# A change to a kernel

A Trainium2 kernel in raw Bass. Each change is traced through the code before it is run; then its result is given, and at the end why.

## The inputs

From the reference program:

~~~python
D_MODEL = 2048
BATCH = 1
SEQ = 256
DEPTH = 1
DEC_BATCH = 8
DEC_SEQ = 1
PAST_LEN = 2048
PAGE_SIZE = 128
HEAD_DIM = 128
N_HEADS = D_MODEL // HEAD_DIM
N_HEADS_SB = N_HEADS // 4
N_HEADS_MEM = 4
N_HEADS_DIL = N_HEADS - N_HEADS_SB - N_HEADS_MEM
W_DIL = N_HEADS_DIL * HEAD_DIM
W_SB = N_HEADS_SB * HEAD_DIM
W_MEM = N_HEADS_MEM * HEAD_DIM
PROJ_W = 3 * W_DIL + 3 * W_SB + W_MEM
DIL_PATTERNS = ((128, 1), (512, 4), (2048, 16))
WIN_MAX = max(w for w, _ in DIL_PATTERNS)
N_MEM = 256
D_FF = ((8 * D_MODEL // 3 + 255) // 256) * 256
ROPE_THETA = 10000.0
RMS_EPS = 1e-6
HALF_STEP = 0.5
Q_BLOCK = 128
ATTN_SCALE = HEAD_DIM ** -0.5
SB_BIAS_INIT = -6.0
POOL_NUM, POOL_DEN = 5, 4
kernel_name = 'hymba_dilated_stickbreak_memory_decoder_step'
~~~

The reference program's inputs, by name, type and shape:

~~~text
x_prompt: float32 [1, 256, 2048]
x_sample: float32 [8, 1, 2048]
mem_prompt: float32 [1, 256, 2048]
cache_win_k: float32 [1, 8, 2048, 8, 128]
cache_win_v: float32 [1, 8, 2048, 8, 128]
cache_sb_k: float32 [1, 160, 128, 4, 128]
cache_sb_v: float32 [1, 160, 128, 4, 128]
cache_mem_k: float32 [1, 8, 256, 4, 128]
cache_mem_v: float32 [1, 8, 256, 4, 128]
page_table: int32 [8, 16]
g_ffn1_pre: float32 [1, 2048]
w_ffn1_gu: float32 [1, 2048, 11264]
w_ffn1_down: float32 [1, 5632, 2048]
g_ffn1_post: float32 [1, 2048]
g_mix_pre: float32 [1, 2048]
w_in: float32 [1, 2048, 5120]
sb_bias: float32 [1, 4]
g_mem: float32 [1, 2048]
w_mem_kv: float32 [1, 2048, 1024]
g_out_a: float32 [1, 1024]
g_out_b: float32 [1, 512]
g_out_m: float32 [1, 512]
w_out: float32 [1, 2048, 2048]
g_mix_post: float32 [1, 2048]
g_ffn2_pre: float32 [1, 2048]
w_ffn2_gu: float32 [1, 2048, 11264]
w_ffn2_down: float32 [1, 5632, 2048]
g_ffn2_post: float32 [1, 2048]
~~~

## The kernel

This version passes the check below. Parts that the changes do not touch are left out, as marked.

~~~python
from contextlib import ExitStack
import numpy as np
import concourse.bass as bass
from concourse import mybir
F32 = mybir.dt.float32
F32R = mybir.dt.float32r
I32 = mybir.dt.int32
ACT = mybir.ActivationFunctionType
ALU = mybir.AluOpType
AX = mybir.AxisListType
P = 128
D_MODEL = 2048
SEQ = 256
DEC = 8
TOK = SEQ + DEC
KT = D_MODEL // P
D_FF = 5632
FF_STEPS = D_FF // 512
# ... lines 19 to 22 left out
H_WIN, H_SB, H_MEM = 8, 4, 4
HEADS = H_WIN + H_SB + H_MEM
W_WIN, W_SB, W_MEM = H_WIN * HD, H_SB * HD, H_MEM * HD
N_MEM = 256
SCALE = HD ** -0.5
EPS = 1e-6
FAR = -1e30
RAW_SLOTS = 4
UNIT_SLOTS = 4
AHEAD = 3
CH_MEM = 0
CH_FFN1 = CH_MEM + 8
CH_IN = CH_FFN1 + 12 * FF_STEPS
CH_OUT = CH_IN + 40
# ... lines 37 to 39 left out
IN_GROUPS = [0, 1, 6, 9, 2, 3, 7, 4, 5, 8]
KB, VA = 8, 12
WIN_PARTS = [(1920, 1, 128), (0, 16, 96), (1536, 4, 96)]
TILES_B = PAGES // 2 + 3 + 1
# ... lines 44 to 60 left out
def share(i, part=None):
    at = (0, SHARE) if part is None else ((0, 3), (3, 5), (5, SHARE))[part]
    return range(min(SHARE * i + at[0], V_TILES), min(SHARE * i + at[1], V_TILES))
def decoder_step(nc, x_prompt, x_sample, mem_prompt, win_k, win_v, sb_k, sb_v, mem_k, mem_v, page_table,
                 gains, w_gu, w_down, w_in, sb_bias, w_mem_kv, w_out, consts, outs):
    (y_prompt, y_sample, nwk_p, nwv_p, nsk_p, nsv_p, nmk_p, nmv_p, nwk_s, nwv_s, nsk_s, nsv_s) = outs
    with ExitStack() as ctx:
# ... lines 68 to 75 left out
        raw = sb("raw", [P, RAW_SLOTS, 4, 512])
        wh = sb("wh", [P, UNIT_SLOTS, 2, 512], F32R)
        wl = sb("wl", [P, UNIT_SLOTS, 2, 512], F32R)
        with ExitStack() as part:
            k_cache = sb("k_cache", [P, K_SLOTS, 1024], F32, part)
        with ExitStack() as part:
            weights = sb("weights", [P, 2 * TILES_B, DEC, 8], F32R, part)
# ... lines 83 to 87 left out
        G = sb("G", [P, P])
        ident = sb("ident", [P, P])
        ones = sb("ones", [P, P])
# ... lines 91 to 96 left out
        eps = sb("eps", [P, 2])
        r_out = sb("r_out", [P, TOK])
        bias = sb("bias", [P, H_SB])
        pages = sb("pages", [1, DEC * PAGES], I32)
        root = sb("root", [P, TOK])
# ... lines 102 to 104 left out
        acc = sb("acc", [P, 3, TOK])
        with ExitStack() as part:
            xh = sb("xh", [P, KT, TOK], F32R, part)
            xl = sb("xl", [P, KT, TOK], F32R, part)
# ... lines 109 to 160 left out
        ps = [ctx.enter_context(nc.psum_tensor(f"ps{i}", [P, 512], F32)) for i in range(8)]
# ... lines 162 to 164 left out
        w_loaded = [sem(f"w_loaded{i}") for i in range(RAW_SLOTS)]
        hi_made, lo_made, unit_used = sem("hi_made"), sem("lo_made"), sem("unit_used")
        first_loaded, const_loaded, rows_loaded, mem_loaded = sem("first_loaded"), sem("const_loaded"), sem("rows_loaded"), sem("mem_loaded")
# ... lines 168 to 170 left out
        NORMS = ["mem", "ffn1", "post1", "mix", "out_a", "out_b", "out_m", "postm", "ffn2", "post2"]
        PREPS = ["mem", "ffn1", "mix", "out", "ffn2"]
        squared = {s: sem(f"squared_{s}") for s in NORMS}
        summed = sem("summed")
        rooted = sem("rooted")
        r_ready = sem("r_ready")
        x_ready = {s: sem(f"x_ready_{s}") for s in ("mix", "out", "ffn2", "end")}
        xh_ready = {s: sem(f"xh_ready_{s}") for s in PREPS}
        xl_ready = {s: sem(f"xl_ready_{s}") for s in PREPS}
        g_done, u_done, d_done = ([sem(f"{n}_done{l}") for l in range(2)] for n in "gud")
# ... lines 181 to 183 left out
        memp_done, memp_read = sem("memp_done"), sem("memp_read")
        mem_turned, mem_rows_made = sem("mem_turned"), sem("mem_rows_made")
        in_done, in_read = sem("in_done"), sem("in_read")
        out_done, out_read = sem("out_done"), sem("out_read")
# ... lines 188 to 196 left out
        sq_made = {s: sem(f"sq_made_{s}") for s in ("post1", "mix", "postm", "ffn2", "post2")}
# ... lines 198 to 212 left out
        scored, s_free, a_made, e_made, p_made, b_done, c_made, pt_made, o_done, o_read = (
            sem(n) for n in ("scored", "s_free", "a_made", "e_made", "p_made", "b_done", "c_made", "pt_made",
                             "o_done", "o_read"))
        y_turned, y_rows_made = sem("y_turned"), [sem(f"y_rows_made{i}") for i in range(2)]
        r_heads = (r_pre, r_post, r_out)
        def nth(name):
# ... lines 219 to 224 stand in the diff
            return ap.rearrange("p (b h) -> p b h", h=n)
        def heads_first(ap):
            return ap.rearrange("p h b -> p b h")
        def over_heads(t, n):
            return t[:].rearrange("p (a t) -> p a t", a=1).to_broadcast([P, n, TOK])
        def take_rows(eng, r):
            t, q = r % 3, r // 3
            dst = out_rows[:, t] if t < 2 else out_rows_s
            dst, src = dst[:, 512 * q:512 * q + 512], ps[r % 8][0:P if t < 2 else DEC, :]
            eng.wait_ge(y_turned, r + 1)
            if r % 2 == 0:
                eng.activation(dst, src, ACT.Copy).then_inc(y_rows_made[0], 1)
            else:
                eng.tensor_copy(dst, src).then_inc(y_rows_made[1], 1)
        block = ctx.enter_context(nc.Block())
        @block.sync
        def _(sp):
            def load_const(tile, src):
                sp.dma_start(tile, src).then_inc(const_loaded, 16)
            def load_chunk(n, slot, src, first=False):
# ... lines 245 to 257 stand in the diff
            load_const(tri[:], consts["tri"])
            load_const(cosT[:], consts["cos"])
            load_const(sinT[:], consts["sin"])
            load_const(win_count[:], consts["win_count"])
            load_const(sb_mask[:], consts["sb_mask"])
            load_const(part_count[:], consts["part_count"])
# ... lines 264 to 270 stand in the diff
                def gate_up(i, n):
                    for half in range(2):
                        for c in range(4):
                            load_chunk(n + 4 * half + c, c,
                                       wgu[:, 4 * c:4 * c + 4, bass.ds(i * 512 + half * D_FF, 512)])
# ... lines 276 to 282 stand in the diff
                        gate_up(i + a, i * 12 + (base - 4 + 12 * a))
                        down(i + (a - 1), i * 12 + (base + 4 + 12 * a))
                down(FF_STEPS - 1, base + 12 * FF_STEPS - 4)
            ffn(0, CH_FFN1)
            win_ = w_in[0].rearrange("(k p) n -> p k n", p=P)
# ... lines 288 to 293 stand in the diff
                    src, col = wout, g - 10
                load_chunk(CH_IN + n, c, src[:, 4 * c:4 * c + 4, 512 * col:512 * col + 512])
            def load_tile(b, k, dst, done, pool, window, memory):
                if k < PAGES // 2:
                    for j in range(2):
                        page = sp.value_load(pages[0:1, bass.ds(b * PAGES + (2 * k + j), 1)])
                        sp.dma_start(dst[:, 512 * j:512 * j + 512],
                                     pool[0][bass.ds(page, 1)].rearrange("a p h d -> p (a h d)")
                                     ).then_inc(done, 16)
                elif k < TILES_B - 1:
                    at, step, n = WIN_PARTS[k - PAGES // 2]
                    src = window[0][bass.ds(b, 1)][:, at:at + step * (n - 1) + 1:step]
                    sp.dma_start(dst[0:n], src.rearrange("a p h d -> p (a h d)")).then_inc(done, 32)
                else:
                    src = memory[0][bass.ds(b, 1)].rearrange("a (t p) h d -> p (a t) (h d)", p=P)
                    sp.dma_start(dst.rearrange("p (t n) -> p t n", t=2), src).then_inc(done, 32)
# ... lines 310 to 315 left out
            sp.wait_ge(squared["mix"], KT)
            sp.wait_ge(xl_ready["mix"], KT)
            sp.dma_start(x_park, xT[:].rearrange("p k t -> p (k t)")).then_inc(x_parked, 16)
            sp.wait_ge(const_loaded, 16 * 8)
            for n in range(12, 16):
                load_in(n)
            sp.wait_ge(x_parked, 16)
# ... lines 323 to 326 left out
            sp.wait_ge(q_stored, 16)
# ... lines 328 to 357 left out
            sp.wait_ge(v_weighed, V_TILES)
            for n in range(42, 45):
                load_in(n)
            sp.dma_start(xT[:].rearrange("p k t -> p (k t)"), x_park).then_inc(x_back, 16)
# ... lines 362 to 364 left out
            for r in range(12):
                t, q = r % 3, r // 3
                sp.wait_ge(y_rows_made[r % 2], r // 2 + 1)
                if t < 2:
                    dst, src = y_prompt[0, P * t:P * t + P, 512 * q:512 * q + 512], out_rows[:, t]
                else:
                    dst, src = y_sample[:, 0, 512 * q:512 * q + 512], out_rows_s
                sp.dma_start(dst, src[:, 512 * q:512 * q + 512]).then_inc(y_stored, 16)
            sp.wait_ge(y_stored, 16 * 12)
        @block.tensor
        def _(pe):
            def unit(v, slot, rh, rl, k0, bank, width, first, last, done=None, guard=None):
                pe.wait_ge(lo_made, v + 1)
                for j in range(4):
                    if first and guard is not None:
                        guard(j)
                    out = ps[bank + j][:, 0:width]
                    for kk in range(2):
                        w_hi = wh[:, slot, kk, P * j:P * j + P]
                        w_lo = wl[:, slot, kk, P * j:P * j + P]
                        pe.matmul(out, w_hi, rh(k0 + kk), start=first and kk == 0, stop=False)
                        pe.matmul(out, w_hi, rl(k0 + kk), start=False, stop=False)
                        mm = pe.matmul(out, w_lo, rh(k0 + kk), start=False, stop=last and kk == 1)
                    if last and j < 3:
                        mm.then_inc(done, 1)
                mm.then_inc(unit_used, 1)
            def group(v, width, bank, done, guard, ready=None):
                for c in range(8):
                    if ready is not None:
# ... lines 394 to 399 stand in the diff
                          ).then_inc(summed, 1)
            pe.wait_ge(first_loaded, 16 * 3)
            pe.transpose(ps[7][:, 0:P], gain_rows[:], ident[:]).then_inc(gains_turned, 1)
            pe.wait_ge(mem_loaded, 32)
            for k in range(KT):
                if k >= 4:
                    pe.wait_ge(turn_read, k - 3)
                for t in range(2):
# ... lines 408 to 419 stand in the diff
                    pe.wait_ge(turn_read, KT + k - 3)
                out = ps[4 + k % 4]
# ... lines 422 to 426 left out
            for i, src in enumerate((memkT, memvT)):
# ... lines 428 to 431 left out
            def ffn(l, base, name, guard_g, guard_u, bank_free):
                u0 = unit_of(base)
                def gate_up(s, v):
                    def g_guard(j):
                        pe.wait_ge(g_read[l], (s - 1) * 4 + (j + 1))
                        pe.wait_ge(y_added[l], s * 16 + (j + 1 - 8))
                    def u_guard(j):
                        pe.wait_ge(u_read[l], (s - 1) * 4 + (j + 1))
                        pe.wait_ge(y_added[l], s * 16 + (j + 1 - 4))
                    group(v, TOK, 0, g_done[l], g_guard)
                    group(v + 8, TOK, 4, u_done[l], u_guard)
                def down(i, par, v, end=False):
                    def guard(q, j):
                        if q >= 2:
                            pe.wait_ge(y_added[l], i * 16 + (16 + 4 * (q - 2) + j + 1))
                        elif end:
                            pe.wait_ge(y_added[l], i * 16 + (8 + 4 * q + j + 1))
                        else:
                            pe.wait_ge((g_read[l], u_read[l])[q], i * 4 + (4 + j + 1))
                    pe.wait_ge(hl_made[l], i * 4 + 4)
                    for q in range(4):
                        for c in range(2):
# ... lines 454 to 464 stand in the diff
                        v = i * 24 + (u0 - 8 + 24 * a)
                        gate_up(i + a, v)
                        down(i + (a - 1), a % 2, v + 16)
                down(FF_STEPS - 1, (FF_STEPS - 1) % 2, u0 - 8 + 24 * FF_STEPS, end=True)
                pe.wait_ge(y_added[l], 16 + 16 * FF_STEPS)
                sum_partitions(("post1", "post2")[l], 0)
            def wait_one(j, s, n):
                if j == 0:
                    pe.wait_ge(s, n)
            ffn(0, CH_FFN1, "ffn1", lambda j: wait_one(j, mem_rows_made, 4), lambda j: None,
                lambda: pe.wait_ge(turn_read, 2 * KT))
            u_in = unit_of(CH_IN)
# ... lines 477 to 488 stand in the diff
            pe.wait_ge(in_read, 16)
            for b in range(4):
# ... lines 491 to 493 left out
            in_group(5, 1, lambda j: pe.wait_ge(q_s_made, j + 1))
# ... lines 495 to 500 left out
            for r in range(18):
# ... lines 502 to 504 left out
                for h in range(4):
                    src = kv[:, 4 * grp + h]
# ... lines 507 to 512 left out
            pe.matmul(ps[6][:, 0:64], ones[:], small[:, 0, 0:64], start=True, stop=True).then_inc(new_score, 1)
# ... lines 514 to 517 left out
            pe.matmul(ps[5][:, 0:512 - page], ones[:], soft[:, page:512], start=False, stop=True,
                      skip_group_check=True).then_inc(s_rem, 1)
# ... lines 520 to 573 left out
            def weigh_values(tile):
# ... lines 575 to 577 left out
                for j in range(2):
                    number, first, last = sum_of(tile, j)
# ... lines 580 to 600 left out
            weigh(HEADS - 1)
            pe.wait_ge(sum_taken, 4 * DEC)
            pe.wait_ge(o_joined, 1)
            for h in range(HEADS):
                mm = pe.transpose(ps[5][:, DEC * h:DEC * h + DEC], o_rows[:, 0, HD * h:HD * h + HD],
                                  ident[0:DEC, 0:DEC])
            mm.then_inc(o_turned, 1)
            pe.wait_ge(sample_sq, 3)
# ... lines 609 to 623 stand in the diff
            pe.wait_ge(rooted, nth("post2"))
            for r in range(12):
                t, q = r % 3, r // 3
# ... lines 627 to 630 left out
                for k in range(4):
                    src = xT[:, 4 * q + k]
# ... lines 633 to 638 left out
        def _(act):
            def split(c, i=0, per=24):
                if isinstance(i, int):
                    c, i = i * per + c, 0
                    if c >= unit_of(CH_END):
                        return
                raw_slot = (c // 2) % RAW_SLOTS
                if c % 2 == 0:
# ... lines 647 to 653 stand in the diff
                src = qT if name == "out" else xT
                width = N_MEM if name == "mem" else TOK
                scale = 1.0 if gain is None else G[:, gain + k:gain + k + 1]
                act.activation(xh[:, k, 0:width], src[:, k, 0:width], ACT.Copy, scale=scale
                               ).then_inc(xh_ready[name], 1)
            def take_root(name, bank, size, before, half=False, width=TOK):
                act.wait_ge(summed, nth(name))
                if before is not None:
                    act.wait_ge(r_ready, nth(before))
# ... lines 663 to 668 stand in the diff
                if k >= 2:
                    act.wait_ge(squared[name], k - 1)
                act.activation(sq[:, k % 2], src[:, k], ACT.Square).then_inc(sq_made[name], 1)
            def squares_behind(name, c):
                if c >= 1:
                    for k in (2 * c - 2, 2 * c - 1):
                        square(name, k, xT)
            act.wait_ge(eps_ready, 2)
            act.wait_ge(gains_ready, 1)
            for c in range(AHEAD):
                split(c)
# ... lines 680 to 689 stand in the diff
                act.activation(dst, ps[i][:], ACT.Copy).then_inc(mem_rows_made, 1)
            def ffn(l, base, name, ready, ready_n, gain, before):
                u0 = unit_of(base)
# ... lines 693 to 696 left out
                def upper_h(s, par):
                    for j in range(4):
                        act.wait_ge(u_read[l], s * 4 + (j + 1))
                        act.activation(hh[:, par, j], hidden[:, j], ACT.Copy).then_inc(hh_made[l], 1)
# ... lines 701 to 715 stand in the diff
                    for a in range(2):
                        at = u0 - 8 + 24 * a + AHEAD
                        for c in range(8):
                            split(at + c, i)
                        silu(i + a)
                        for c in range(8, 16):
                            split(at + c, i)
# ... lines 723 to 726 left out
                for q in range(4):
                    for c in range(2):
                        split(u0 - 8 + 24 * FF_STEPS + 2 * q + c + AHEAD)
                    if q >= 1:
                        for k in range(4 * q - 4, 4 * q):
                            square(post, k, y, y_added[l], 16 * FF_STEPS + k + 1)
                for k in range(12, 16):
                    square(post, k, y, y_added[l], 16 * FF_STEPS + k + 1)
                take_root(("post1", "post2")[l], 0, D_MODEL, name, half=True)
            act.wait_ge(xl_ready["mem"], KT)
            act.wait_ge(unit_used, 16)
            ffn(0, CH_FFN1, "ffn1", turn_read, KT, G_PRE1, "mem")
            u_in = unit_of(CH_IN)
# ... lines 740 to 750 stand in the diff
                    if j < 3:
                        act.wait_ge(in_done, g * 3 + (j + 1))
                    else:
                        act.wait_ge(unit_used, g * 8 + (u_in + 8))
                    act.activation(kv[:, bass.ds(g * 4 + (j - 16), 1)].rearrange("p a t -> p (a t)"),
                                   ps[4 * par + j][:, 0:TOK], ACT.Copy).then_inc(in_read, 1)
            for c in range(32, 40):
                split(u_in + c + AHEAD)
            act.wait_ge(in_read, 16)
            take_kv(4, 0)
            for b in range(4):
                act.wait_ge(q_turned, b + 1)
                act.activation(q_s[:, 512 * b:512 * b + 512], ps[4 + b][0:DEC, :], ACT.Copy).then_inc(q_s_made, 1)
# ... lines 764 to 772 left out
            for r in range(18):
                grp, t = r // 3, r % 3
                act.wait_ge(kv_turned, r + 1)
                if grp < 3 or t == 2:
# ... lines 777 to 780 left out
                    act.activation(rows[0:n, slot], ps[r % 4][0:n, :], ACT.Copy).then_inc(kv_rows_made, 1)
# ... lines 782 to 806 left out
            def exps(i):
                nonlocal steps
                h, par = i, i % 2
                if is_sb(h):
                    act.wait_ge(scored, i + 1)
                    act.wait_ge(b_done, i)
                    act.activation(zt[:], ps[par][:], ACT.Identity, scale=SCALE,
                                   bias=bias[:, h - H_WIN:h - H_WIN + 1]).then_inc(s_free, 1)
# ... lines 815 to 823 left out
                for t in range(2):
# ... lines 825 to 829 left out
                    else:
                        ins = act.activation(sm[:, par, t], ps[par][:, SEQ * t:SEQ * t + SEQ], ACT.Exp,
                                             scale=SCALE, bias=shift, accum_out=mx[:, par, 4 + t:5 + t])
                        if t == 1:
                            ins.then_inc(e_made, 1)
            def turned_weights(i):
                par = i % 2
# ... lines 837 to 866 left out
            act.activation(weights[:, 0:PAGES, :, 0:4], zsb[:], ACT.Copy).then_inc(weight_hi, 1)
            act.wait_ge(p_ready, 3)
            for c in range(3):
                act.activation(weights[:, PAGES + 2 * c:PAGES + 2 * c + 2, :, 0:4],
                               zw[:, :, c].rearrange("p b (a h) -> p a b h", a=2), ACT.Copy).then_inc(weight_hi, 1)
# ... lines 872 to 894 left out
            for i, (name, n) in enumerate((("out_a", W_WIN), ("out_b", W_SB), ("out_m", W_MEM))):
                act.wait_ge(summed, nth(name))
                act.wait_ge(banks_open, 1)
                act.activation(r_heads[i][:], ps[i][:, 0:TOK], ACT.Sqrt, scale=1.0 / n, bias=eps[:, 0:1]
                               ).then_inc(rooted, 1)
            u_out = unit_of(CH_OUT)
            for slot in range(2):
                act.wait_ge(rows_stored[slot], 16 * 6)
# ... lines 903 to 914 stand in the diff
            take_root("postm", 0, D_MODEL, "out_m")
            ffn(1, CH_FFN2, "ffn2", x_ready["ffn2"], 0, G_PRE2, "postm")
# ... lines 917 to 919 left out
        def _(dve):
# ... lines 921 to 927 left out
            def split(c, i=0, per=24):
                if isinstance(i, int):
                    c, i = i * per + c, 0
# ... lines 931 to 938 stand in the diff
                src = qT if name == "out" else xT
                width = N_MEM if name == "mem" else TOK
                up = xh[:, k, 0:width].bitcast(F32)
                if gain is None:
                    dve.tensor_tensor(xl[:, k, 0:width], src[:, k, 0:width], up, ALU.subtract
                                      ).then_inc(xl_ready[name], 1)
                else:
                    dve.scalar_tensor_tensor(out=xl[:, k, 0:width], in0=src[:, k, 0:width],
                                             scalar=G[:, gain + k:gain + k + 1], in1=up,
                                             op0=ALU.mult, op1=ALU.subtract).then_inc(xl_ready[name], 1)
            def invert(name, dst, width=TOK):
                dve.wait_ge(rooted, nth(name))
                dve.reciprocal(dst[:, 0:width], root[:, 0:width]).then_inc(r_ready, 1)
            def block_ready(j, done, group, last_unit):
                if j < 3:
                    dve.wait_ge(done, group * 3 + (j + 1))
                else:
                    dve.wait_ge(unit_used, last_unit + 1)
            dve.memset(eps[:, 0:1], EPS).then_inc(eps_ready, 1)
            dve.memset(eps[:, 1:2], 4 * EPS).then_inc(eps_ready, 1)
            dve.wait_ge(gains_turned, 1)
            dve.tensor_copy(G[:], ps[7][:, 0:P]).then_inc(gains_ready, 1)
            for k in range(KT):
                dve.wait_ge(turned, k + 1)
                dve.tensor_copy(xT[:, k, 0:N_MEM], ps[k % 4][:, 0:N_MEM]).then_inc(turn_read, 1)
            dve.wait_ge(gains_ready, 1)
            for c in range(AHEAD):
                split(c)
# ... lines 967 to 981 stand in the diff
                                  ).then_inc(memp_read, 1)
            dve.wait_ge(squared["mem"], KT)
            for k in range(KT):
                dve.wait_ge(turned, KT + k + 1)
# ... lines 986 to 991 left out
                                                 ).then_inc(y_scaled[name], 1)
            def ffn(l, base, name, gain, post_gain, then, bring_in=None):
# ... lines 994 to 1000 stand in the diff
                        dve.wait_ge(hh_made[l], s * 4 + (j + 1))
                        dve.tensor_tensor(hl[:, par, j], hidden[:, j], hh[:, par, j].bitcast(F32), ALU.subtract
                                          ).then_inc(hl_made[l], 1)
                    for j in range(4):
                        block_ready(j, u_done[l], s, v + 15)
# ... lines 1006 to 1018 left out
                if bring_in is not None:
                    bring_in(0)
                    bring_in(1)
                for c in range(8):
                    if bring_in is not None:
# ... lines 1024 to 1037 stand in the diff
                    for a in range(2):
                        at = u0 - 8 + 24 * a
                        v = i * 24 + at
                        for c in range(8):
                            split(at + c + AHEAD, i)
                        take_gate(i + a, v)
                        for c in range(8, 16):
                            split(at + c + AHEAD, i)
# ... lines 1046 to 1056 left out
                dve.wait_ge(r_ready, nth(then))
            ffn(0, CH_FFN1, "ffn1", G_PRE1, G_POST1, "post1")
            u_in = unit_of(CH_IN)
            update_pair("mix", 0, G_POST1)
            update_pair("mix", 1, G_POST1)
            for c in range(8):
# ... lines 1063 to 1079 stand in the diff
                    if 16 + 8 * a + c + AHEAD < 32:
                        split(u_in + 16 + 8 * a + c + AHEAD)
                take_projection(2, a, qT, 8 + 4 * a)
# ... lines 1083 to 1198 left out
            def first_pass(i):
                par = i % 2
# ... lines 1201 to 1227 left out
            def second_pass(i):
                par = i % 2
# ... lines 1230 to 1291 left out
            dve.wait_ge(o_read, HEADS)
            def normed(c):
                if c in (0, H_WIN // 2, (H_WIN + H_SB) // 2):
                    a = 0 if c == 0 else 1 if c == H_WIN // 2 else 2
                    dve.wait_ge(rooted, nth("out_a") + a)
                    dve.reciprocal(r_heads[a][:], r_heads[a][:]).then_inc(r_ready, 1)
                    dve.wait_ge(r_ready, nth("out_a") + a)
# ... lines 1299 to 1304 left out
            u_out = unit_of(CH_OUT)
            dve.wait_ge(lo_made, u_out + AHEAD)
            normed(0)
            normed(1)
            for c in range(8):
# ... lines 1310 to 1322 stand in the diff
            ffn(1, CH_FFN2, "ffn2", G_PRE2, G_POST2, "post2", lambda c: update_pair("ffn2", c, G_POSTM))
            for c in range(8):
                update_pair("end", c, G_POST2)
# ... lines 1326 to 1328 left out
        def _(pool):
# ... lines 1330 to 1335 left out
            def squares(name, src, tiles, ready, a=0, width=TOK, before=None):
                if before is not None:
                    pool.wait_ge(summed, nth(before))
                for n, k in enumerate(tiles):
                    ready(k)
                    x = src[:, k, 0:width]
                    if n == 0:
                        pool.tensor_tensor(acc[:, a, 0:width], x, x, ALU.mult).then_inc(squared[name], 1)
                        continue
                    settled(pool.tensor_tensor(sq[:, k % 2, 0:width], x, x, ALU.mult))
                    pool.wait_ge(squared[name], n)
                    pool.tensor_tensor(acc[:, a, 0:width], acc[:, a, 0:width], sq[:, k % 2, 0:width], ALU.add
                                       ).then_inc(squared[name], 1)
                pool.wait_ge(squared[name], len(tiles))
            def add_square(name, k, before):
                if k == 0:
                    pool.wait_ge(summed, nth(before))
                pool.wait_ge(sq_made[name], k + 1)
                if k == 0:
                    pool.tensor_copy(acc[:, 0], sq[:, 0]).then_inc(squared[name], 1)
                else:
# ... lines 1357 to 1369 stand in the diff
                pool.wait_ge(sum_taken, number + 1)
                b, group = number // 4, (2, 0, 1, 3)[number % 4]
                pool.dma_start(o_scratch[b, group].rearrange("a (h n) -> (a h) n", h=4), sums[:, number % 3]
                               ).then_inc(sum_stored[number % 3], 16)
            def head_square(h):
                a = (h >= H_WIN) + (h >= H_WIN + H_SB)
                name, n = ("out_a", "out_b", "out_m")[a], h - (0, H_WIN, H_WIN + H_SB)[a]
                pool.wait_ge(o_read, h + 1)
                x = qT[:, h, 0:SEQ]
                if n == 0:
                    if a == 0:
                        pool.wait_ge(summed, nth("mix"))
                    pool.tensor_tensor(acc[:, a, 0:SEQ], x, x, ALU.mult).then_inc(squared[name], 1)
                    return
                settled(pool.tensor_tensor(sq[:, h % 2, 0:SEQ], x, x, ALU.mult))
                pool.wait_ge(squared[name], n)
                pool.tensor_tensor(acc[:, a, 0:SEQ], acc[:, a, 0:SEQ], sq[:, h % 2, 0:SEQ], ALU.add
                                   ).then_inc(squared[name], 1)
                if h in (H_WIN - 1, H_WIN + H_SB - 1):
                    pool.wait_ge(squared[name], n + 1)
            tiles = list(range(KT))
            squares("mem", xT, tiles, lambda k: pool.wait_ge(turn_read, k + 1), width=N_MEM)
            pool.wait_ge(turned, 2 * KT)
            pool.memset(y[:], 0.0).then_inc(y_added[0], 16)
            squares("ffn1", xT, tiles, lambda k: pool.wait_ge(turn_read, KT + k + 1), before="mem")
# ... lines 1395 to 1404 left out
            ffn(0)
            for k in range(KT):
                add_square("post1", k, "ffn1")
            update("mix", "post1")
            u_in = unit_of(CH_IN)
            def split(c, i=0):
                pool.wait_ge(hi_made, i * 16 + (c + 1))
                part = slice(2 * (c % 2), 2 * (c % 2) + 2)
                pool.tensor_tensor(wl[:, c % UNIT_SLOTS], raw[:, (c // 2) % RAW_SLOTS, part],
                                   wh[:, c % UNIT_SLOTS].bitcast(F32), ALU.subtract).then_inc(lo_made, 1)
            def scale_kv(g, block):
                for j in range(4):
                    pool.wait_ge(in_read, g * 4 + (j + 1))
                    x = kv[:, bass.ds(block + j, 1)].rearrange("p a t -> p (a t)")
                    pool.tensor_tensor(x, x, r_pre[:], ALU.mult).then_inc(kv_scaled, 1)
            pool.wait_ge(lo_made, u_in + 32)
            for c in range(AHEAD):
                split(u_in + 32 + c)
            for c in range(8):
                split(u_in + 32 + AHEAD + c)
# ... lines 1425 to 1436 left out
            for r in range(18):
                grp, t = r // 3, r % 3
                dst_p, dst_s, col = ((nwk_p, nwk_s, 0), (nwk_p, nwk_s, 4), (nsk_p, nsk_s, 0),
# ... lines 1440 to 1473 left out
def shape_constants():
# ... lines 1475 to 1484 left out
    before = (s.T < q.T).astype(f)
# ... lines 1486 to 1533 left out
~~~

## The check

Each version is built for the chip and then run in the instruction-level simulator with its race detector on. The run must end, and the outputs must be finite and agree with the reference within bounds. A version can fail by a data race, a semaphore race, a deadlock, NaN or inf, wrong values, a read of memory that it has not written, or a refusal by the build. The simulator fills memory that was never written with NaN and refuses most reads of bytes that still belong to an earlier tile.

## Change 1, to the kernel above

~~~diff
--- before.py
+++ after.py
@@ -219,6 +219,10 @@
             return NORMS.index(name) + 1
         def unit_of(chunk):
             return 2 * chunk
+        def raw_unit(c):
+            chunk, n = divmod(c, 2)
+            beside = CH_IN <= chunk < CH_IN + 8 or CH_OUT <= chunk < CH_OUT + 8
+            return raw[:, chunk % RAW_SLOTS, n:4:2] if beside else raw[:, chunk % RAW_SLOTS, 2 * n:2 * n + 2]
         def is_sb(h):
             return H_WIN <= h < H_WIN + H_SB
         def per_head(ap, n):
@@ -245,13 +249,23 @@
                 if not first:
                     sp.wait_ge(lo_made, 2 * n - 6)
                 sp.dma_start(raw[:, slot], src).then_inc(w_loaded[slot], 16)
+            def load_pair(n, c, weights, cols, first=False):
+                if not first:
+                    sp.wait_ge(lo_made, 2 * n - 6)
+                src = weights.rearrange("(k p) (g n) -> p g k n", p=P, n=512)[:, cols, 2 * c:2 * c + 2]
+                sp.dma_start(raw[:, n % RAW_SLOTS].rearrange("p (g k) n -> p g k n", g=2), src
+                             ).then_inc(w_loaded[n % RAW_SLOTS], 16)
+            def load_neighbours(n, c, weights, col):
+                sp.wait_ge(lo_made, 2 * n - 6)
+                src = weights.rearrange("(k p) n -> p k n", p=P)[:, 2 * c:2 * c + 2, 512 * col:512 * col + 1024]
+                sp.dma_start(raw[:, n % RAW_SLOTS].rearrange("p (k g) n -> p k (g n)", g=2), src
+                             ).then_inc(w_loaded[n % RAW_SLOTS], 16)
             for tile, src in ((gain_rows, gains), (ident, consts["ident"]), (ones, consts["ones"])):
                 sp.dma_start(tile[:], src).then_inc(first_loaded, 16)
             for t in range(2):
                 sp.dma_start(mem_rows[:, t], mem_prompt[0, P * t:P * t + P]).then_inc(mem_loaded, 16)
-            wmem = w_mem_kv[0].rearrange("(k p) n -> p k n", p=P)
             for n in range(4):
-                load_chunk(n, n, wmem[:, 4 * n:4 * n + 4, 0:512], first=True)
+                load_pair(n, n, w_mem_kv[0], slice(0, 2), first=True)
             for t in range(2):
                 sp.dma_start(x_rows[:, t], x_prompt[0, P * t:P * t + P]).then_inc(rows_loaded, 16)
             sp.dma_start(xs_rows[:], x_sample[:, 0]).then_inc(rows_loaded, 16)
@@ -264,7 +278,7 @@
             load_const(bias[:], sb_bias.to_broadcast([P, H_SB]))
             load_const(pages[:], page_table.rearrange("b p -> (b p)").rearrange("(a n) -> a n", a=1))
             for n in range(4, 8):
-                load_chunk(n, n % 4, wmem[:, 4 * (n - 4):4 * (n - 4) + 4, 512:1024])
+                load_pair(n, n, w_mem_kv[0], slice(0, 2))
             def ffn(l, base):
                 wgu = w_gu[l][0].rearrange("(k p) n -> p k n", p=P)
                 wdn = w_down[l][0].rearrange("(k p) n -> p k n", p=P)
@@ -276,7 +290,8 @@
                 def down(i, n):
                     for q in range(4):
                         load_chunk(n + q, q, wdn[:, bass.ds(i * 4, 4), 512 * q:512 * q + 512])
-                gate_up(0, base)
+                for c in range(8):
+                    load_pair(base + c, c, w_gu[l][0], slice(0, FF_STEPS + 1, FF_STEPS))
                 for pair in range(0, (FF_STEPS - 1) // 2):
                     i = pair * 2 + 1
                     for a in range(2):
@@ -288,6 +303,12 @@
             wout = w_out[0].rearrange("(k p) n -> p k n", p=P)
             def load_in(n):
                 g, c = divmod(n, 4)
+                if n < 8:
+                    load_neighbours(CH_IN + n, n, w_in[0], IN_GROUPS[0])
+                    return
+                if 40 <= n < 48:
+                    load_neighbours(CH_IN + n, n - 40, w_out[0], 0)
+                    return
                 if n < 40:
                     src, col = win_, IN_GROUPS[g]
                 else:
@@ -394,6 +415,20 @@
                         pe.wait_ge(ready, 2 * c + 2)
                     unit(v + c, c % UNIT_SLOTS, lambda k: xh[:, k, 0:width], lambda k: xl[:, k, 0:width],
                          2 * c, bank, width, c == 0, c == 7, done, guard)
+            def two_groups(v, width, banks, done, guard, ready, between):
+                for c in range(8):
+                    pe.wait_ge(ready, 2 * c + 2)
+                    for n in range(2):
+                        if c == 7 and n == 1:
+                            between()
+                        unit(v + 2 * c + n, (2 * c + n) % UNIT_SLOTS, lambda k: xh[:, k, 0:width],
+                             lambda k: xl[:, k, 0:width], 2 * c, banks[n], width, c == 0, c == 7, done[n], guard[n])
+            def sum_beside(name):
+                pe.wait_ge(squared[name], KT)
+                pe.matmul(ps[7][:, TOK:512], ones[:], acc[:, 0, 0:512 - TOK], start=True, stop=True,
+                          skip_group_check=True)
+                pe.matmul(ps[6][:, TOK:2 * TOK + TOK - 512], ones[:], acc[:, 0, 512 - TOK:TOK], start=True, stop=True,
+                          skip_group_check=True).then_inc(summed, 1)
             def sum_partitions(name, bank, a=0, width=TOK):
                 pe.wait_ge(squared[name], {"out_a": H_WIN, "out_b": H_SB, "out_m": H_MEM}.get(name, KT))
                 pe.matmul(ps[bank][:, 0:width], ones[:], acc[:, a, 0:width], start=True, stop=True
@@ -408,12 +443,14 @@
                     mm = pe.transpose(ps[k % 4][:, P * t:P * t + P], mem_rows[:, t, P * k:P * k + P], ident[:])
                 mm.then_inc(turned, 1)
             pe.wait_ge(gains_ready, 1)
-            group(0, N_MEM, 4, memp_done, None, xl_ready["mem"])
             pe.wait_ge(turn_read, KT)
-            sum_partitions("mem", 0, width=N_MEM)
+            def sum_memory():
+                pe.wait_ge(squared["mem"], KT)
+                pe.matmul(ps[7][:, N_MEM:2 * N_MEM], ones[:], acc[:, 0, 0:N_MEM], start=True, stop=True,
+                          skip_group_check=True).then_inc(summed, 1)
+            two_groups(0, N_MEM, (4, 0), (memp_done, memp_done), (None, None), xl_ready["mem"], sum_memory)
+            pe.wait_ge(rows_loaded, 48)
             pe.wait_ge(rooted, nth("mem"))
-            group(8, N_MEM, 0, memp_done, None)
-            pe.wait_ge(rows_loaded, 48)
             pe.wait_ge(memp_read, 4)
             for k in range(KT):
                 if k >= 4:
@@ -454,11 +491,9 @@
                             unit(v + (2 * q + c), (2 * q + c) % UNIT_SLOTS,
                                  lambda k: hh[:, par, k], lambda k: hl[:, par, k],
                                  2 * c, 4 * (q % 2), TOK, c == 0, c == 1, d_done[l], lambda j: guard(q, j))
-                group(u0, TOK, 0, g_done[l], guard_g, xl_ready[name])
                 bank_free()
-                sum_partitions(name, 7)
-                pe.wait_ge(rooted, nth(name))
-                group(u0 + 8, TOK, 4, u_done[l], guard_u)
+                two_groups(u0, TOK, (0, 4), (g_done[l], u_done[l]), (guard_g, guard_u), xl_ready[name],
+                           lambda: sum_beside(name))
                 for pair in range(0, (FF_STEPS - 1) // 2):
                     i = pair * 2 + 1
                     for a in range(2):
@@ -477,12 +512,10 @@
             def in_group(g, par, guard=None):
                 def before_last(j):
                     pe.wait_ge(in_read, (g - 2) * 4 + (j + 1))
-                group(g * 8 + u_in, TOK, 4 * par, in_done, before_last if guard is None else guard,
-                      xl_ready["mix"] if isinstance(g, int) and g == 0 else None)
+                group(g * 8 + u_in, TOK, 4 * par, in_done, before_last if guard is None else guard)
             pe.wait_ge(rooted, nth("post1"))
-            in_group(0, 0, lambda j: None)
-            sum_partitions("mix", 7)
-            in_group(1, 1, lambda j: wait_one(j, rooted, nth("mix")))
+            two_groups(u_in, TOK, (0, 4), (in_done, in_done), (None, None), xl_ready["mix"],
+                       lambda: sum_beside("mix"))
             for g in range(2, 5):
                 in_group(g, g % 2)
             pe.wait_ge(roped, 1)
@@ -609,15 +642,12 @@
             for i, name in enumerate(("out_a", "out_b", "out_m")):
                 sum_partitions(name, i, a=i)
             u_out = unit_of(CH_OUT)
-            for g in range(4):
-                def guard(j):
-                    if g == 0:
-                        pe.wait_ge(o_read, HEADS)
-                    elif g == 1:
-                        wait_one(j, rooted, nth("out_m"))
-                    else:
-                        pe.wait_ge(out_read, 4 * (g - 2) + j + 1)
-                group(u_out + 8 * g, TOK, 4 * ((g + 1) % 2), out_done, guard, xl_ready["out"] if g == 0 else None)
+            two_groups(u_out, TOK, (4, 0), (out_done, out_done),
+                       (lambda j: wait_one(j, o_read, HEADS), lambda j: wait_one(j, rooted, nth("out_m"))),
+                       xl_ready["out"], lambda: None)
+            for g in range(2, 4):
+                group(u_out + 8 * g, TOK, 4 * ((g + 1) % 2), out_done,
+                      lambda j: pe.wait_ge(out_read, 4 * (g - 2) + j + 1))
             pe.wait_ge(out_read, 16)
             sum_partitions("postm", 0)
             ffn(1, CH_FFN2, "ffn2", lambda j: wait_one(j, rooted, nth("postm")), lambda j: None, lambda: None)
@@ -647,7 +677,7 @@
                     act.wait_ge(w_loaded[raw_slot], i * (per // 8 * 16) + 16 * (c // 8 + 1))
                 if c >= UNIT_SLOTS or not isinstance(i, int):
                     act.wait_ge(unit_used, i * per + (c - UNIT_SLOTS + 1))
-                act.activation(wh[:, c % UNIT_SLOTS], raw[:, raw_slot, 2 * (c % 2):2 * (c % 2) + 2], ACT.Copy
+                act.activation(wh[:, c % UNIT_SLOTS], raw_unit(c), ACT.Copy
                                ).then_inc(hi_made, 1)
             def upper(name, k, ready, n, gain):
                 act.wait_ge(ready, n)
@@ -663,6 +693,13 @@
                 f = 4.0 if half else 1.0
                 act.activation(root[:, 0:width], ps[bank][:, 0:width], ACT.Sqrt, scale=f / size,
                                bias=eps[:, 1:2] if half else eps[:, 0:1]).then_inc(rooted, 1)
+            def root_beside(name, before):
+                act.wait_ge(summed, nth(name))
+                if before is not None:
+                    act.wait_ge(r_ready, nth(before))
+                act.activation(root[:, 0:512 - TOK], ps[7][:, TOK:512], ACT.Sqrt, scale=1.0 / D_MODEL, bias=eps[:, 0:1])
+                act.activation(root[:, 512 - TOK:TOK], ps[6][:, TOK:2 * TOK + TOK - 512], ACT.Sqrt,
+                               scale=1.0 / D_MODEL, bias=eps[:, 0:1]).then_inc(rooted, 1)
             def square(name, k, src, ready=None, n=0):
                 if ready is not None:
                     act.wait_ge(ready, n)
@@ -680,10 +717,11 @@
             for c in range(8):
                 for k in (2 * c, 2 * c + 1):
                     upper("mem", k, turn_read, k + 1, G_MEM)
-                split(c + AHEAD)
-            take_root("mem", 0, D_MODEL, None, width=N_MEM)
-            for c in range(8, 16):
-                split(c + AHEAD)
+                split(2 * c + AHEAD)
+                split(2 * c + 1 + AHEAD)
+            act.wait_ge(summed, nth("mem"))
+            act.activation(root[:, 0:N_MEM], ps[7][:, N_MEM:2 * N_MEM], ACT.Sqrt, scale=1.0 / D_MODEL, bias=eps[:, 0:1]
+                           ).then_inc(rooted, 1)
             for i in range(4):
                 act.wait_ge(mem_turned, i + 1)
                 dst = mem_out[:, i] if i < 2 else memv[:, i - 2]
@@ -701,15 +739,14 @@
                 for c in range(8):
                     for k in (2 * c, 2 * c + 1):
                         upper(name, k, ready, ready_n + k + 1, gain)
-                    split(u0 + c + AHEAD)
                     if name != "ffn1":
                         squares_behind(name, c)
-                if name != "ffn1":
-                    squares_behind(name, 8)
-                take_root(name, 7, D_MODEL, before)
+                        if c == 7:
+                            squares_behind(name, 8)
+                    split(u0 + 2 * c + AHEAD)
+                    split(u0 + 2 * c + 1 + AHEAD)
+                root_beside(name, before)
                 silu(0)
-                for c in range(8, 16):
-                    split(u0 + c + AHEAD)
                 upper_h(0, 0)
                 for pair in range(0, (FF_STEPS - 1) // 2):
                     i = pair * 2 + 1
@@ -740,11 +777,13 @@
             for c in range(8):
                 for k in (2 * c, 2 * c + 1):
                     upper("mix", k, x_ready["mix"], k + 1, G_PREM)
-                split(u_in + c + AHEAD)
                 squares_behind("mix", c)
-            squares_behind("mix", 8)
-            take_root("mix", 7, D_MODEL, "post1")
-            for c in range(8, 32):
+                if c == 7:
+                    squares_behind("mix", 8)
+                split(u_in + 2 * c + AHEAD)
+                split(u_in + 2 * c + 1 + AHEAD)
+            root_beside("mix", "post1")
+            for c in range(16, 32):
                 split(u_in + c + AHEAD)
             def take_kv(g, par):
                 for j in range(4):
@@ -903,12 +942,12 @@
             for c in range(8):
                 for k in (2 * c, 2 * c + 1):
                     upper("out", k, x_ready["out"], k + 1, None)
-                split(u_out + c + AHEAD)
-            for g in range(1, 4):
+                split(u_out + 2 * c + AHEAD)
+                split(u_out + 2 * c + 1 + AHEAD)
+            for g in range(2, 4):
                 for c in range(8):
                     split(u_out + 8 * g + c + AHEAD)
-                    if c % 2 == 1:
-                        k = 4 * g - 4 + c // 2
+                    for k in ([c] if g == 2 else [8 + c // 2] if c % 2 == 1 else []):
                         square("postm", k, y, out_read, k + 1)
             for k in range(12, 16):
                 square("postm", k, y, out_read, k + 1)
@@ -931,8 +970,7 @@
                     if c >= unit_of(CH_END):
                         return
                 dve.wait_ge(hi_made, i * per + (c + 1))
-                part = slice(2 * (c % 2), 2 * (c % 2) + 2)
-                dve.tensor_tensor(wl[:, c % UNIT_SLOTS], raw[:, (c // 2) % RAW_SLOTS, part],
+                dve.tensor_tensor(wl[:, c % UNIT_SLOTS], raw_unit(c),
                                   wh[:, c % UNIT_SLOTS].bitcast(F32), ALU.subtract).then_inc(lo_made, 1)
             def lower(name, k, gain):
                 dve.wait_ge(xh_ready[name], k + 1)
@@ -967,15 +1005,14 @@
             for c in range(8):
                 for k in (2 * c, 2 * c + 1):
                     lower("mem", k, G_MEM)
-                split(c + AHEAD)
+                split(2 * c + AHEAD)
+                split(2 * c + 1 + AHEAD)
             invert("mem", r_post, N_MEM)
             dve.wait_ge(r_ready, nth("mem"))
             for j in range(4):
-                block_ready(j, memp_done, 0, 7)
+                block_ready(j, memp_done, 0, 14)
                 dve.tensor_tensor(memkT[:, j], ps[4 + j][:, 0:N_MEM], r_post[:, 0:N_MEM], ALU.mult
                                   ).then_inc(memp_read, 1)
-            for c in range(8, 16):
-                split(c + AHEAD)
             for j in range(4):
                 block_ready(j, memp_done, 1, 15)
                 dve.tensor_tensor(memvT[:, j], ps[j][:, 0:N_MEM], r_post[:, 0:N_MEM], ALU.mult
@@ -994,7 +1031,7 @@
                 u0 = unit_of(base)
                 def take_gate(s, v):
                     for j in range(4):
-                        block_ready(j, g_done[l], s, v + 7)
+                        block_ready(j, g_done[l], s, v + (14 if s == 0 else 7))
                         dve.tensor_tensor(gate[:, j], ps[j][:, 0:TOK], r_pre[:], ALU.mult).then_inc(g_read[l], 1)
                 def take_up(s, v, par):
                     def rest(j):
@@ -1024,14 +1061,13 @@
                         bring_in(c + 2)
                     for k in (2 * c, 2 * c + 1):
                         lower(name, k, gain)
-                    split(u0 + c + AHEAD)
+                    split(u0 + 2 * c + AHEAD)
+                    split(u0 + 2 * c + 1 + AHEAD)
                 invert(name, r_pre)
                 dve.wait_ge(r_ready, nth(name))
                 if l == 0:
                     dve.wait_ge(mem_stored, 16 * 4)
                 take_gate(0, u0)
-                for c in range(8, 16):
-                    split(u0 + c + AHEAD)
                 take_up(0, u0, 0)
                 for pair in range(0, (FF_STEPS - 1) // 2):
                     i = pair * 2 + 1
@@ -1063,17 +1099,16 @@
                 update_pair("mix", c + 2, G_POST1)
                 for k in (2 * c, 2 * c + 1):
                     lower("mix", k, G_PREM)
-                split(u_in + c + AHEAD)
+                split(u_in + 2 * c + AHEAD)
+                split(u_in + 2 * c + 1 + AHEAD)
             invert("mix", r_pre)
             dve.wait_ge(r_ready, nth("mix"))
             def take_projection(g, a, dst, at):
                 for j in range(4):
-                    block_ready(j, in_done, g + a, g * 8 + (u_in + 8 * a + 7))
+                    block_ready(j, in_done, g + a, u_in + 14 + a if g == 0 else g * 8 + (u_in + 8 * a + 7))
                     dve.tensor_tensor(dst[:, bass.ds(at + j, 1)].rearrange("p a t -> p (a t)"),
                                       ps[4 * a + j][:, 0:TOK], r_pre[:], ALU.mult).then_inc(in_read, 1)
             take_projection(0, 0, qT, 0)
-            for c in range(8, 16):
-                split(u_in + c + AHEAD)
             take_projection(0, 1, qT, 4)
             for a in range(2):
                 for c in range(8):
@@ -1310,13 +1345,14 @@
                 normed(c + 2)
                 for k in (2 * c, 2 * c + 1):
                     lower("out", k, None)
-                split(u_out + c + AHEAD)
+                split(u_out + 2 * c + AHEAD)
+                split(u_out + 2 * c + 1 + AHEAD)
             for g in range(4):
-                if g > 0:
+                if g > 1:
                     for c in range(8):
                         split(u_out + 8 * g + c + AHEAD)
                 for j in range(4):
-                    block_ready(j, out_done, g, u_out + 8 * g + 7)
+                    block_ready(j, out_done, g, u_out + (14 + g if g < 2 else 8 * g + 7))
                     dve.tensor_copy(y[:, 4 * g + j], ps[4 * ((g + 1) % 2) + j][:, 0:TOK]).then_inc(out_read, 1)
             invert("postm", r_post)
             dve.wait_ge(r_ready, nth("postm"))
@@ -1357,13 +1393,13 @@
                     pool.wait_ge(squared[name], k)
                     pool.tensor_tensor(acc[:, 0], acc[:, 0], sq[:, k % 2], ALU.add).then_inc(squared[name], 1)
             def update(name, before=None):
-                for k in range(KT + 4):
+                for k in range(KT + 2):
                     if k < KT:
                         pool.wait_ge(y_scaled[name], k + 1)
                         pool.tensor_tensor(xT[:, k], xT[:, k], y[:, k], ALU.add).then_inc(x_ready[name], 1)
-                    if before is not None and k % 2 == 1 and k >= 5:
-                        add_square(name, k - 5, before)
-                        add_square(name, k - 4, before)
+                    if before is not None and k % 2 == 1 and k >= 3:
+                        add_square(name, k - 3, before)
+                        add_square(name, k - 2, before)
             def store(dst, src, s=stored):
                 pool.dma_start(dst, src).then_inc(s, 16)
             def store_sum(number):
~~~

### Trace

1. Hunks in order.
- `raw_unit` is a new view of `raw`: stride 2 for chunks CH_IN..+7 and CH_OUT..+7, halves otherwise.
- `load_pair` and `load_neighbours` fill `raw` with two column groups × two k tiles. They serve memory chunks 0-7, the first gate/up chunks, and `load_in` for n<8 and 40..47.
- PE gains `two_groups`, `sum_beside` (ps[7] and ps[6] past column 264) and `sum_memory` (ps[7] 256:512).
- Memory uses banks (4, 0), ffn and mix use (0, 4), out uses (4, 0).
- ACT: `split` reads `raw_unit`, `root_beside` is new, and splits go two per c. The squares are moved and the postm squares respaced.
- DVE: `split` reads `raw_unit`, splits go two per c, and `block_ready` units become 14 and 15.
- Pool: `update` runs KT+2 trips with the add lag cut by two.

2. Do the loads and `raw_unit` agree? `load_pair` writes raw index g*2+k. Unit 2c+n outside the beside range reads `2 * n:2 * n + 2`, which is group n with k=0,1. `load_neighbours` writes index k*2+g and unit n reads `n:4:2`, giving n and n+2, again group n with k=0,1. Gate/up: D_FF/512 = 11, and `slice(0, 12, 11)` gives columns 0 and 11, gate 0 and up 0. Memory is 1024 wide, groups 0 and 1. IN_GROUPS[0], [1] are 0 and 1, so 512*0..1024 matches. These layouts agree for the engines that use `raw_unit`.

3. Slot reuse in `raw`: chunk n waits for `lo_made` 2n-6, that is units 2n-8 and 2n-7 of chunk n-4 done. Chunk 4 waits for 2, chunk 7 for 8. The ranges are unchanged and still correct.

4. Can the double splits deadlock? ACT at c makes units 2c+3 and 2c+4; unit 2c+4 needs `unit_used` 2c+1, so unit 2c finished. PE runs unit 2c once `xl_ready` is 2c+2 and `lo_made` is 2c+1, both from earlier or same-trip work in DVE. At c=0, split(4) needs unit 0, which needs tiles 0 and 1 only. At c=7, split(18) needs 15 units used, and unit 14 precedes `between()`. No cycle.

5. Squares for mix and ffn2. ACT at c squares 2c-2 and 2c-1, needing `squared` 2c-2 for the second. Pool trip k=2c-1 adds 2c-4 and 2c-3, bringing `squared` to 2c-2. Pool trip 2c+1 first adds x (raising `x_ready` to 2c+2, which ACT's `upper` wants) and then waits for `sq_made` 2c. The last trip k=17 adds 14 and 15, with ACT's squares issued before split(17). That chain moves. PE waits for `squared` KT only before unit 15, and nothing in ACT's c=7 trip needs unit 15.

6. Memory sum. Group A is banks 4-7 and group B banks 0-3. At c=7, n=1, `sum_memory` writes ps[7] 256:512 with `start=True`. Group A's last unit, v+14, is already issued, and a later matmul completes after it in program order. Clearing ps[7]'s bits harms nothing, since no accumulation is open there. DVE reads ps[7] only after `rooted`, and ACT's root read precedes that increment. `turn_read` KT is waited for before bank 0 is opened. Here the placement is sound.

7. Now the same question for ffn: `two_groups(u0, TOK, (0, 4), ...)` with `sum_beside`. Group A is banks 0-3 and group B is banks 4-7. By hand for l=0:
- c=0, n=1: unit u0+1 opens ps[4..7] with `start=first and kk == 0`, tiles 0-1.
- c=1..6: units u0+3 to u0+13 accumulate tiles 2-13 into ps[4..7].
- c=7, n=0: unit u0+14 closes banks 0-3.
- c=7, n=1: `between()` runs before unit u0+15. `sum_beside` issues `pe.matmul(ps[7][:, TOK:512], ones[:], ..., start=True, ...)` and then ps[6] 264:280 with `start=True`.
Banks 6 and 7 still hold an open group with tiles 0-13 summed.

8. What does that start flag do? The Trainium skill (PSUM page) states that a `first_mm` matmul clears the written bits over the whole 2 KiB bank in the quadrants it writes, not only over its own columns. The output spans 128 partitions, so all four quadrants of ps[7] and ps[6] lose their bits for columns 0:264 as well. Data stays but bits are clear. Unit u0+15 then runs with `first` false, so its first matmul `pe.matmul(out, w_hi, rh(k0 + kk), start=False, ...)` at kk=0 finds clear bits and overwrites. The following five accumulate. ps[6] and ps[7] end with tiles 14-15 only; tiles 0-13 are gone. `skip_group_check=True` silences the group check and leaves the bits as they are.

9. Consequence: `take_up(0, ...)` reads up blocks j=2,3 from those banks, two of the four 128-wide blocks of the first 512 hidden columns. Finite but wrong. The same call in mix, `two_groups(u_in, TOK, (0, 4), ..., sum_beside("mix"))`, loses tiles 0-13 for qT blocks 6 and 7, two whole query heads of window attention. ffn2 repeats it. No semaphore order changes this; PE order alone fixes it on every schedule.

10. Are the sums themselves right? 512-264 = 248 columns in ps[7], acc 0:248; ps[6] 264:280 holds acc 248:264. `root_beside` reads exactly those and joins 0:248 with 248:264. Scales match D_MODEL. The norms are right. DVE touches banks 0-7 only after `rooted`, so no bank conflict arises there.

11. Pool's own `split` is unchanged: `part = slice(2 * (c % 2), 2 * (c % 2) + 2)`. Is it used on a beside chunk? It starts at u_in+32, chunk CH_IN+16, outside the range. DVE later has `dve.wait_ge(lo_made, u_out + AHEAD)` before resuming at u_out+AHEAD, which suggests that Pool makes units u_out..u_out+2, where ACT's `wh` comes from indices n, n+2. Unit u_out would then subtract raw[1] against raw[2]'s high part, giving finite wrong low parts. The lines issuing those splits are left out, so this stays a second, unproved fault of the same kind.

12. Out phase: banks (4, 0), `between` empty, and the guard for bank 0 waits for `rooted` out_m, after ACT read ps[0..2]. `block_ready` units u_out+14 and +15 are the last units of groups A and B; `out_done` reaches 3 at unit 14 and 6 at 15. Postm squares at g=2 wait for `out_read` up to 8, supplied by groups 0 and 1. It closes.

13. Weighing: no deadlock, race or unwritten read appears in the printed lines. The written bits cleared by `sum_beside` in banks 6 and 7 are certain on every schedule and show up as finite numbers in mix's heads and the first feed-forward step. The possible Pool layout mismatch would point the same way. The forecast is wrong values.

Verdict before the run: it gives wrong values (chance of passing: 3 in 100).

### Result

The version failed with a data race.

~~~text
PsumBankConflict: PSUM bank conflict (core 0): Activation READ(ps7) and the earlier PE WRITE(ps7) both use PSUM bank 7, partitions 0-31, and nothing orders them: the earlier instruction is PE instruction #863 and engine Activation is only synchronized with PE instructions through #844.
Prior Instruction I-3792 :  PE Matmult out=[dt.float32@ps7_set:[[512, 128], [1, 264]]] in=[dt.float32r@xh_set+3696:[[4224, 128], [1, 264]], dt.float32r@wh_set+3456:[[4096, 128], [1, 128]]] start_tensor_calc=False stop_tensor_calc=False tile_size=(128, 128) tile_position=(0, 0) 
Current Instruction I-21253 : ACT Activation wait:S[r_ready]>=1 out=[dt.float32@root_set:[[264, 128], [1, 248]]] in=[dt.float32@ps7_set+264:[[512, 128], [1, 248]], dt.float32@eps_set:[[2, 128], [1, 1]], 0.00048828125, 0] func=ActivationFunctionType.Sqrt 
~~~

## Trying a fix

Activation reads ps7 columns 264:512, the first `root_beside` activation; the earlier PE write #863 covers columns 0:264 of the same bank. If #844 is the second matmul of `sum_beside`, which raises `summed`, unit u0+15 follows: six matmuls per block put the first for j=3, into ps[7], at 844+18+1=863. `summed` therefore cannot order it before the read. Step 6's memory placement uses closed group A; the change's ffn and mix calls instead put sums in open group B, which steps 7 and 8 already fault for cleared bits. The sums need banks closed by unit 14 and guarded until `rooted`: ps[3] and ps[2]. A later `summed` would delay the root unnecessarily and leave the cleared bits. Pool's `split` likely reaches u_out to u_out+2, so it needs `raw_unit` too, numbered as its `hi_made` wait numbers units.

~~~diff
--- before.py
+++ after.py
@@ -426,7 +426,7 @@
             def sum_beside(name):
                 pe.wait_ge(squared[name], KT)
-                pe.matmul(ps[7][:, TOK:512], ones[:], acc[:, 0, 0:512 - TOK], start=True, stop=True,
+                pe.matmul(ps[3][:, TOK:512], ones[:], acc[:, 0, 0:512 - TOK], start=True, stop=True,
                           skip_group_check=True)
-                pe.matmul(ps[6][:, TOK:2 * TOK + TOK - 512], ones[:], acc[:, 0, 512 - TOK:TOK], start=True, stop=True,
+                pe.matmul(ps[2][:, TOK:2 * TOK + TOK - 512], ones[:], acc[:, 0, 512 - TOK:TOK], start=True, stop=True,
                           skip_group_check=True).then_inc(summed, 1)
             def sum_partitions(name, bank, a=0, width=TOK):
@@ -698,6 +698,6 @@
                 if before is not None:
                     act.wait_ge(r_ready, nth(before))
-                act.activation(root[:, 0:512 - TOK], ps[7][:, TOK:512], ACT.Sqrt, scale=1.0 / D_MODEL, bias=eps[:, 0:1])
-                act.activation(root[:, 512 - TOK:TOK], ps[6][:, TOK:2 * TOK + TOK - 512], ACT.Sqrt,
+                act.activation(root[:, 0:512 - TOK], ps[3][:, TOK:512], ACT.Sqrt, scale=1.0 / D_MODEL, bias=eps[:, 0:1])
+                act.activation(root[:, 512 - TOK:TOK], ps[2][:, TOK:2 * TOK + TOK - 512], ACT.Sqrt,
                                scale=1.0 / D_MODEL, bias=eps[:, 0:1]).then_inc(rooted, 1)
             def square(name, k, src, ready=None, n=0):
@@ -1446,6 +1446,5 @@
             def split(c, i=0):
                 pool.wait_ge(hi_made, i * 16 + (c + 1))
-                part = slice(2 * (c % 2), 2 * (c % 2) + 2)
-                pool.tensor_tensor(wl[:, c % UNIT_SLOTS], raw[:, (c // 2) % RAW_SLOTS, part],
+                pool.tensor_tensor(wl[:, c % UNIT_SLOTS], raw_unit(i * 16 + c),
                                    wh[:, c % UNIT_SLOTS].bitcast(F32), ALU.subtract).then_inc(lo_made, 1)
             def scale_kv(g, block):
~~~

Unit 14 closes banks 0-3 before `sum_beside`, and unit 15 writes only banks 4-7, so neither the read nor the start flags touch an open group. PE reuses ps[2] and ps[3] only after `g_read` or `in_read`, both behind `rooted`. Sum columns and widths stay the same. Pool now follows the paired layout if it splits output units. The main risks are its left-out callers, which might pass an `i` that is no Python integer, and other hidden timing dependencies. Chance of passing: 85 in 100.

The patched version passed the check.

The run confirms that the patched version passes; it was not run on a chip. The patch cures the fault: both sums now sit in banks that PE has finished with and reopens only after `rooted`. No wait is added, and the paired loads and `two_groups` stay. The Pool `split` edit rests on left-out callers, and no run tested it alone, so its need is not proven.

## Why change 1 failed

The deciding rule is the PSUM page's in the Trainium skill: two engines on one bank × quadrant collide even at disjoint columns.

Before the change, `sum_partitions(name, 7)` ran between the two groups. PE then waited for `rooted` before the up group opened bank 7, in mix through the guard at j=0.

By the same page a chip would be harmed if the accesses overlap: `PSUM_COLLISION` and mostly wrong reads (not run).

The trace in hindsight. Step 10 went wrong: "DVE touches banks 0-7 only after `rooted`, so no bank conflict arises there." It tested DVE only, while the pair was ACT against PE. Step 7 had already put `sum_beside` before unit u0+15 in banks 4 to 7. Step 13's finding of no race falls with it.

Steps 7 to 9 named the right matmuls with another effect. By the PSUM page the start flag does clear the bits of the open groups, so the lost partial sums are a likely second fault, but the conflict was reported first. The patched version lacks it, since ps[2] and ps[3] are closed by then.

Step 11's possible Pool mismatch is also removed there: Pool's `split` now reads `raw_unit(i * 16 + c)`. No run shows either effect alone.

To carry over. When a matmul result is placed in the spare columns of a PSUM bank, list every PE write to that bank issued after the increment that releases its reader. See that each one in the reader's quadrants is ordered after the read, and check the start flag against any group still open in that bank and those quadrants.
